# A change to a kernel

A Trainium2 kernel in Tile. Each change is traced through the code before it is run; then its result is given, and at the end why.

## The inputs

From the reference program:

~~~python
D_MODEL = 1024
BATCH = 1
SEQ = 512
DEPTH = 2
HEAD_DIM = 64
N_HEADS_MOBA = 4
N_HEADS_FOX = 4
N_HEADS_MLA = 4
N_HEADS_DIL = 4
W_MOBA = N_HEADS_MOBA * HEAD_DIM
W_FOX = N_HEADS_FOX * HEAD_DIM
W_DIL = N_HEADS_DIL * HEAD_DIM
MOBA_BLOCK = 256
MOBA_TOPK = 3
MOBA_Q_CHUNK = 64
Q_BLOCK = 128
MLA_Q_RANK = 192
MLA_KV_RANK = 128
MLA_NOPE_DIM = 64
MLA_ROPE_DIM = 32
MLA_V_DIM = 64
MLA_Q_UP = N_HEADS_MLA * (MLA_NOPE_DIM + MLA_ROPE_DIM)
MLA_KV_UP = N_HEADS_MLA * (MLA_NOPE_DIM + MLA_V_DIM)
W_MLA = N_HEADS_MLA * MLA_V_DIM
DILATED_CONFIGS = ((128, 1), (512, 4), (2048, 16))
ROPE_THETA = 10000.0
RMS_EPS = 1e-6
D_FF = -(-8 * D_MODEL // (3 * 256)) * 256
IN_SIZES = (3 * W_MOBA, 3 * W_FOX, N_HEADS_FOX, MLA_Q_RANK, MLA_KV_RANK, MLA_ROPE_DIM, 3 * W_DIL)
D_IN = 3 * W_MOBA + 3 * W_FOX + N_HEADS_FOX + MLA_Q_RANK + MLA_KV_RANK + MLA_ROPE_DIM + 3 * W_DIL
MIX_WIDTH = W_MOBA + W_FOX + W_MLA + W_DIL
kernel_name = "hybrid_parallel_heads_decoder"
def setup_inputs(seed: int = 0) -> dict:
    key = jax.random.key(seed)
    ks = jax.random.split(key, 16)
    f32 = jnp.float32
    def nrm(k, shape, fan_in):
        return jax.random.normal(k, shape, f32) * (fan_in ** -0.5)
    def gain(k, dim):
        return 1.0 + 0.02 * jax.random.normal(k, (DEPTH, dim), f32)
    x = jax.random.normal(ks[0], (BATCH, SEQ, D_MODEL), f32)
    positions = jnp.broadcast_to(jnp.arange(SEQ, dtype=jnp.int32)[None, :], (BATCH, SEQ))
    return {
        "x": x,
        "positions": positions,
        "w_in": nrm(ks[1], (DEPTH, D_MODEL, D_IN), D_MODEL),
        "b_forget": 0.1 * jax.random.normal(ks[2], (DEPTH, N_HEADS_FOX), f32),
        "g_mla_q": gain(ks[3], MLA_Q_RANK),
        "w_mla_q_up": nrm(ks[4], (DEPTH, MLA_Q_RANK, MLA_Q_UP), MLA_Q_RANK),
        "g_mla_kv": gain(ks[5], MLA_KV_RANK),
        "w_mla_kv_up": nrm(ks[6], (DEPTH, MLA_KV_RANK, MLA_KV_UP), MLA_KV_RANK),
        "w_out": nrm(ks[7], (DEPTH, MIX_WIDTH, D_MODEL), MIX_WIDTH),
        "g_pre_mix": gain(ks[8], D_MODEL),
        "g_post_mix": gain(ks[9], D_MODEL),
        "w_gate": nrm(ks[10], (DEPTH, D_MODEL, D_FF), D_MODEL),
        "w_up": nrm(ks[11], (DEPTH, D_MODEL, D_FF), D_MODEL),
        "w_down": nrm(ks[12], (DEPTH, D_FF, D_MODEL), D_FF),
        "g_pre_ffn": gain(ks[13], D_MODEL),
        "g_post_ffn": gain(ks[14], D_MODEL),
    }
def setup_inputs(seed=0):
    import zlib
    import numpy as np
    out = dict(_drawn_inputs(seed))
    spreads = {}
    factors = {'g_mla_q': 8.0, 'g_mla_kv': 7.451, 'g_post_ffn': 3.47, 'b_forget': 6.057}
    for name, (base, spread) in spreads.items():
        noise = np.random.default_rng([zlib.crc32(name.encode()), seed]).standard_normal(out[name].shape)
        drawn = base * np.exp(spread * noise) if base else spread * noise
        out[name] = __import__('jax').numpy.asarray(drawn.astype(out[name].dtype))
    for name, factor in factors.items():
        out[name] = (out[name] * factor).astype(out[name].dtype)
    return out
~~~

## The kernel

This version passes the check below.

~~~python
import math
import numpy as np
import concourse.bass as bass
import concourse.tile as tile
from concourse import mybir
from concourse._compat import with_exitstack
F32 = mybir.dt.float32
F32R = mybir.dt.float32r
I32 = mybir.dt.int32
AF = mybir.ActivationFunctionType
ALU = mybir.AluOpType
PSUM = bass.MemoryType.PSUM
P = 128
S = 512
NT = S // P
D = 1024
KD = D // P
FF = 2816
KF = FF // P
EPS = 1e-6
NEG = -1e30
C_MOBA, C_FOX, C_LAT, C_DIL = 0, 768, 1536, 1892
N_LAT = 356
NR, NTMP, NPART, WRAW, WSPL = 12, 5, 3, 5, 6
PRW = P * NT * (NT + 1) // 2
SHARE_MIX, SHARE_HEADS, SHARE_FFN = 4, 10, 2
L_CQ, L_CKV, L_KR = 4, 196, 324
K_ID, K_TRI, K_CAUSAL, K_DIL, K_SGN, K_FQ, K_FR = 0, 128, 256, 768, 1280, 1281, 1282
K_SEL = K_FR + 16
K_ROW = K_SEL + 4
K_ALL = K_ROW + 4
def _constants():
    c = np.zeros((P, K_ALL), np.float32)
    p = np.arange(P)
    c[:, K_ID:K_ID + P] = np.eye(P)
    c[:, K_TRI:K_TRI + P] = p[:, None] <= p[None, :]
    d = p[:, None] - np.arange(S)[None, :] + (S - P)
    c[:, K_CAUSAL:K_CAUSAL + S] = np.where(d >= 0, 0.0, NEG)
    m = (d <= 128).astype(int) + (d % 4 == 0) + (d % 16 == 0)
    c[:, K_DIL:K_DIL + S] = np.where((d >= 0) & (m > 0), np.log(np.maximum(m, 1)), NEG)
    c[:, K_SGN] = np.where(p % 64 < 32, -1.0, 1.0)
    c[:, K_FQ] = (10000.0 ** (-(p % 32) / 32.0)).astype(np.float32)
    c[:, K_FR:K_FR + 16] = (10000.0 ** (-np.arange(16) / 16.0)).astype(np.float32)
    r = np.arange(16)
    for o in (0, 32):
        c[o + r, K_SEL + r % 4] = 1.0
        c[o + r, K_ROW + r // 4] = -1.0
    return c
def _two_pi_parts():
    parts, rest = [], 2.0 * math.pi
    for _ in range(3):
        e = math.floor(math.log2(rest)) - 7
        v = math.floor(rest / 2.0 ** e) * 2.0 ** e
        parts.append(v)
        rest -= v
    parts.append(float(np.float32(rest)))
    return parts
def f32(ap):
    return ap.bitcast(F32)
@with_exitstack
def decoder(ctx, tc, x, positions, w_in, b_forget, g_mla_q, w_mla_q_up, g_mla_kv, w_mla_kv_up,
            w_out, g_pre_mix, g_post_mix, w_gate, w_up, w_down, g_pre_ffn, g_post_ffn, consts, out):
    nc = tc.nc
    depth = w_in.shape[0]
    keep = ctx.enter_context(tc.tile_pool(name="keep", bufs=1))
    wp = ctx.enter_context(tc.tile_pool(name="wp", bufs=1))
    small = ctx.enter_context(tc.tile_pool(name="small", bufs=8))
    ps_mm = ctx.enter_context(tc.tile_pool(name="ps_mm", bufs=3, space=PSUM))
    ps_s = ctx.enter_context(tc.tile_pool(name="ps_s", bufs=2, space=PSUM))
    ps_t = ctx.enter_context(tc.tile_pool(name="ps_t", bufs=2, space=PSUM))
    ps_o = ctx.enter_context(tc.tile_pool(name="ps_o", bufs=1, space=PSUM))
    def bank(pool, name):
        return pool.tile([P, 512], F32, name=name, tag=pool.name)
    scratch = ctx.enter_context(tc.tile_pool(name="scratch", bufs=1, space=bass.MemoryType.DRAM))
    x_mid = [scratch.tile([S, D], F32, name=f"x_mid{l}") for l in range(depth - 1)]
    def R(dt, name):
        return keep.tile([P, 512], dt, name=name, tag="ring", bufs=NR)
    def T(dt, name):
        return keep.tile([P, 512], dt, name=name, tag="temp", bufs=NTMP)
    def H(name):
        return keep.tile([P, 512], F32, name=name, tag="part", bufs=NPART)
    def slot(tag, dt, name):
        n = 6 if tag == "E" else 4
        return keep.tile([P, n, 512], dt, name=name, tag="slot" + tag)[:, 0:4, :]
    def load_x(l, t):
        xt = [R(F32, "xt") for _ in range(2)]
        src = x[0] if l == 0 else x_mid[l - 1]
        for c in range(2):
            nc.sync.dma_start(xt[c], src[t * P:(t + 1) * P, 512 * c:512 * c + 512])
        return xt
    cst = keep.tile([P, K_ALL], F32, name="cst")
    x0 = load_x(0, 0)
    nc.scalar.dma_start(cst[:, K_ID:K_TRI], consts[:, K_ID:K_TRI])
    ident = cst[:, K_ID:K_ID + P]
    tri = cst[:, K_TRI:K_TRI + P]
    ones = keep.tile([P, P], F32, name="ones")
    nc.vector.memset(ones, 1.0)
    warm = small.tile([P, 1], F32, name="warm", tag="warm", bufs=1)
    nc.scalar.activation(warm, ones[:, 0:1], AF.Square)
    mhalf = keep.tile([P, 2], F32, name="mhalf")
    nc.vector.memset(mhalf, -0.5)
    cosT = keep.tile([P, S], F32, name="cosT")
    sinT = keep.tile([P, S], F32, name="sinT")
    cosN = keep.tile([P, NT, 16], F32, name="cosN")
    sinN = keep.tile([P, NT, 16], F32, name="sinN")
    ptb = [keep.tile([P, 512], F32R, name=f"ptb{i}") for i in range(2)]
    for z in ptb:
        nc.vector.memset(f32(z[:, 0:P]), 0.0)
    cpad = keep.tile([P, P], F32, name="cpad")
    nc.gpsimd.memset(cpad, 0.0)
    sel = keep.tile([P, 4], F32R, name="sel")
    def gain(src, l, queue=nc.scalar):
        g = [R(F32, "gain") for _ in range(2)]
        for c in range(2):
            queue.dma_start(g[c], src[l:l + 1, 512 * c:512 * c + 512].broadcast_to([P, 512]))
        return g
    chunk_no = [0]
    pool_share = [SHARE_MIX]
    def weights(src, shape, into=None):
        raw = wp.tile([P] + shape, F32, name="wraw", tag="wraw", bufs=WRAW)
        if into is None:
            hi = wp.tile([P] + shape, F32R, name="whi", tag="whi", bufs=WSPL)
            lo = wp.tile([P] + shape, F32R, name="wlo", tag="wlo", bufs=WSPL)
        else:
            hi, lo = into
        nc.sync.dma_start(raw, src)
        nc.scalar.copy(hi, raw)
        chunk_no[0] += 1
        if pool_share[0] and chunk_no[0] % pool_share[0] == 0:
            nc.gpsimd.tensor_tensor(lo, raw, f32(hi), op=ALU.subtract)
        else:
            nc.vector.tensor_tensor(lo, raw, f32(hi), op=ALU.subtract)
        return hi, lo
    def weights_twice(src, shape):
        raw = wp.tile([P] + shape, F32, name="wraw", tag="wraw", bufs=WRAW)
        hi = wp.tile([P] + shape, F32R, name="whi", tag="whi", bufs=WSPL)
        lo = wp.tile([P] + shape, F32R, name="wlo", tag="wlo", bufs=WSPL)
        for i in range(2):
            nc.sync.dma_start(raw[64 * i:64 * i + 64], src)
        nc.scalar.copy(hi, raw)
        nc.vector.tensor_tensor(lo[0:64], raw[0:64], f32(hi[0:64]), op=ALU.subtract)
        return hi, lo
    def w_cols(l, c0, n, k0, kn):
        return w_in[l, k0 * P:(k0 + kn) * P, c0:c0 + n].rearrange("(k p) c -> p k c", p=P)
    def weights_v(l, c0, i):
        return weights(w_cols(l, c0, 256, 2 * i, 2), [2, 256])
    last_mm = [None]
    def mm3(ps, a_hi, a_lo, b_hi, b_lo, start, stop):
        nc.tensor.matmul(ps, a_hi, b_hi, start=start, stop=False)
        nc.tensor.matmul(ps, a_hi, b_lo, start=False, stop=False)
        last_mm[0] = nc.tensor.matmul(ps, a_lo, b_hi, start=False, stop=stop)
    def pre_norm(t, xt, g, h):
        hn, r = norm_stats(xt)
        norm_scale(xt, g, hn, r)
        return norm_turn(t, norm_transpose(hn), h)
    def norm_stats(xt):
        ss = small.tile([P, 2], F32, name="ss", tag="ss")
        hn = [T(F32, "hn") for _ in range(2)]
        for j in range(2):
            square_mean(hn[j], xt[j], ss[:, j:j + 1])
        return hn, row_rstd(ss)
    def norm_scale(xt, g, hn, r):
        for j in range(2):
            nc.vector.scalar_tensor_tensor(hn[j], xt[j], r, g[j], op0=ALU.mult, op1=ALU.mult)
        return hn
    def norm_transpose(hn):
        pts = []
        for j in range(2):
            pt = bank(ps_t, "hnT")
            for k in range(4):
                nc.tensor.transpose(pt[:, k * P:(k + 1) * P], hn[j][:, k * P:(k + 1) * P], ident)
            pts.append(pt)
        return pts
    def norm_turn(t, pts, h):
        for j in range(2):
            v = pts[j].rearrange("p (k t) -> p k t", k=4)
            hi, lo = [h[i][j][:, :, t * P:(t + 1) * P] for i in range(2)]
            last = nc.scalar.copy(hi, v), nc.vector.tensor_tensor(lo, v, f32(hi), op=ALU.subtract)
        return last
    def square_mean(junk, src, ss):
        nc.scalar.activation(junk, src, AF.Square, scale=D ** -0.5, accum_out=ss)
    def row_rstd(ss):
        r = small.tile([P, 1], F32, name="rstd", tag="rstd")
        nc.gpsimd.tensor_scalar(r, ss[:, 0:1], ss[:, 1:2], EPS, op0=ALU.add, op1=ALU.add)
        nc.gpsimd.tensor_tensor(r, r, mhalf[:, 0:1], op=ALU.pow)
        return r
    def rope_tables():
        pos = T(F32, "pos")
        posn = small.tile([P, NT], F32, name="posn", tag="posn", bufs=1)
        posi = T(I32, "posi")
        posni = small.tile([P, NT], I32, name="posni", tag="posni", bufs=1)
        nc.scalar.dma_start(posi, positions[0:1, :].broadcast_to([P, S]))
        nc.scalar.dma_start(posni, positions.rearrange("o (t p) -> p (o t)", p=P))
        nc.vector.tensor_copy(pos, posi)
        nc.vector.tensor_copy(posn, posni)
        nc.vector.tensor_scalar(pos, pos, cst[:, K_FQ:K_FQ + 1], None, op0=ALU.mult)
        angn = small.tile([P, NT * 16], F32, name="angn", tag="angn", bufs=1)
        for t in range(NT):
            nc.vector.tensor_scalar(angn[:, 16 * t:16 * (t + 1)], cst[:, K_FR:K_FR + 16], posn[:, t:t + 1], None, op0=ALU.mult)
        kn = small.tile([P, NT * 16], F32, name="kn", tag="kn", bufs=1)
        magic = 1.5 * 2.0 ** 23
        pi = 3.1415925
        for ang, k, ct, st in ((angn, kn, cosN.rearrange("p t j -> p (t j)"), sinN.rearrange("p t j -> p (t j)")),
                               (pos, f32(posi), cosT, sinT)):
            nc.vector.tensor_scalar(k, ang, 1.0 / (2.0 * math.pi), magic, op0=ALU.mult, op1=ALU.add)
            nc.vector.tensor_scalar(k, k, magic, None, op0=ALU.subtract)
            for c in _two_pi_parts():
                nc.vector.scalar_tensor_tensor(ang, k, -c, ang, op0=ALU.mult, op1=ALU.add)
            nc.vector.tensor_scalar(ang, ang, pi, -pi, op0=ALU.min, op1=ALU.max)
            nc.vector.tensor_scalar(k, ang, -1.0, None, op0=ALU.mult)
            nc.vector.tensor_tensor(k, k, ang, op=ALU.max)
            nc.vector.tensor_scalar(k, k, -1.0, math.pi / 2.0, op0=ALU.mult, op1=ALU.add)
            nc.scalar.activation(ct, k, AF.Sin)
            nc.scalar.activation(st, ang, AF.Sin)
        nc.vector.tensor_scalar(sinT, sinT, cst[:, K_SGN:K_SGN + 1], None, op0=ALU.mult)
    def mixing(l, h_in, in_slots, out_slots, w_first):
        def hh(k, ts=slice(0, S)):
            return h_in[0][k // 4][:, k % 4, ts]
        def hl(k, ts=slice(0, S)):
            return h_in[1][k // 4][:, k % 4, ts]
        mix = {}
        def proj_v(c0, tag):
            w = []
            vt = new_v(tag)
            def fetch():
                w.extend(w_first if w_first and c0 == C_FOX + 512 else [weights_v(l, c0, i) for i in range(4)])
            def step(t):
                ps = bank(ps_mm, "ps_v")
                ts = slice(t * P, (t + 1) * P)
                for k in range(KD):
                    hi, lo = w[k // 2]
                    mm3(ps[:, 0:256], hh(k, ts), hl(k, ts), hi[:, k % 2, :], lo[:, k % 2, :], k == 0, k == KD - 1)
                    yield 0.33
                put_v(vt, t, ps[:, 0:256].rearrange("p (a b d) -> p a b d", a=2, b=2))
            return vt, [(None if t else fetch, lambda t=t: step(t), 2.6) for t in range(NT)]
        def new_v(tag):
            return slot(tag, F32R, "v").rearrange("p t (c d) -> p t c d", d=64)
        def put_v(vt, t, src):
            v = vt[:, t].rearrange("p (a c) d -> p a c d", a=2)
            hi, lo = v[:, :, 0:4:3, :], v[:, :, 1:3, :]
            nc.scalar.copy(hi, src)
            nc.vector.tensor_tensor(lo, src, f32(hi), op=ALU.subtract)
        def fetch_T(c0):
            return [weights(w_cols(l, c0, P, 4 * i, 4), [4, P]) for i in range(2)]
        def proj_T(w):
            ps = bank(ps_mm, "ps_qk")
            for i in range(2):
                hi, lo = w[i]
                for j in range(4):
                    k = 4 * i + j
                    mm3(ps, hi[:, j, :], lo[:, j, :], hh(k), hl(k), k == 0, k == KD - 1)
                    yield 0.65
            return ps
        def rope(ps, scale):
            a = T(F32, "rope_a")
            b = T(F32, "rope_b")
            nc.scalar.mul(a, ps, scale)
            for i in range(4):
                o = i ^ 1
                nc.sync.dma_start(b[32 * o:32 * o + 32, :], a[32 * i:32 * i + 32, :])
            nc.vector.tensor_tensor(a, a, cosT, op=ALU.mult)
            nc.gpsimd.tensor_tensor(b, b, sinT, op=ALU.mult)
            nc.vector.tensor_tensor(a, a, b, op=ALU.add)
            return a
        def q_pair(src, scale):
            r = []
            for i in range(2):
                q = R(F32R, "q_stk")
                own, oth = slice(64 * i, 64 * i + 64), slice(64 - 64 * i, 128 - 64 * i)
                nc.scalar.mul(q[own], src[own], scale)
                nc.vector.scalar_tensor_tensor(q[oth], src[own], scale, f32(q[own]), op0=ALU.mult, op1=ALU.subtract)
                r.append(q)
            return r
        def k_pair(src):
            r = []
            kl = R(F32R, "kl_stk")
            for i in range(2):
                kh = R(F32R, "kh_stk")
                own, oth = slice(64 * i, 64 * i + 64), slice(64 - 64 * i, 128 - 64 * i)
                nc.scalar.copy(kh[own], src[own])
                nc.scalar.copy(kh[oth], src[own])
                nc.vector.tensor_tensor(kl[own], src[own], f32(kh[own]), op=ALU.subtract)
                r.append((kh, kl[own]))
            return r
        def proj_qk(c0, rotary):
            passes = {}
            q = {}
            w = {}
            def fetch(j):
                w[j] = fetch_T(c0 + P * (2 * (j % 2) + j // 2))
            def step_q(i):
                ps = yield from proj_T(w[2 * i])
                q[i] = q_pair(rope(ps, 0.125), 1.0) if rotary else q_pair(ps, 0.125)
            def step_k(i):
                ps = yield from proj_T(w[2 * i + 1])
                for j, (kh, kl) in enumerate(k_pair(rope(ps, 1.0) if rotary else ps)):
                    passes[2 * i + j] = [(q[i][j], kh), (q[i][j][64 * j:64 * j + 64], kl)]
            return passes, [(lambda j=j: fetch(j), lambda j=j: (step_k if j % 2 else step_q)(j // 2), 5.2) for j in range(4)]
        units_done = [0]
        half_mix = {}
        fox_add = {}
        def attention(e0, tag, passes, vt, bias, spans, outer, more=None):
            units = [(h, sp) for sp in spans for h in range(4)] if outer else [(h, sp) for h in range(4) for sp in spans]
            return [(attend(e0, tag, h, sp[0], sp[1], passes, vt, bias, more), sum(sp) * (sp[1] - sp[0]) + sp[1], lambda h=h: h in passes)
                    for h, sp in units]
        def run(steps):
            for fetch, go, _ in steps:
                if fetch:
                    fetch()
                for _ in go():
                    pass
        def weave(parts):
            steps = [st for _, fill in parts for st in fill]
            def stream():
                for fetch, go, _ in steps:
                    if fetch:
                        fetch()
                    yield from go()
            work = stream()
            owed = [0.0]
            def spend(cost):
                owed[0] += cost
                while owed[0] > 0:
                    got = next(work, None)
                    if got is None:
                        owed[0] = 0.0
                        return
                    owed[0] -= got
            plan = []
            for units, fill in parts:
                rate = sum(f[2] for f in fill) / sum(u[1] for u in units)
                plan += [(gen, rate * weight, ready) for gen, weight, ready in units]
            def begin(i):
                while not plan[i][2]():
                    owed[0] -= next(work)
                next(plan[i][0])
            begin(0)
            for i, (gen, cost, _) in enumerate(plan):
                if i + 1 < len(plan):
                    begin(i + 1)
                for _ in gen:
                    spend(cost / 2)
            spend(1e9)
        def attend(e0, tag, h, qa, qb, passes, vt, bias, more):
            neg = small.tile([P, NT], F32, name="neg", tag="neg", bufs=3)
            e = e0 + h // 2
            nq = qb - qa
            den = small.tile([P, nq], F32, name="den", tag="den", bufs=4)
            pr = keep.tile([P, PRW], F32, name="pr", tag="pr", bufs=2)
            offs = {}
            off = 0
            for qt in range(qa, qb):
                nk = (qt + 1) * P
                ps = bank(ps_s, "ps_s")
                w = max(256, nk)
                terms = passes[h] + ([more[h]] if more else [])
                n = len(terms)
                for i, (a, b) in enumerate(terms):
                    nc.tensor.matmul(ps[:, 0:w], a if a.shape[-1] == P else a[:, qt * P:(qt + 1) * P], b[:, 0:w],
                                     start=i == 0, stop=i == n - 1)
                p = pr[:, off:off + nk]
                nc.vector.tensor_tensor_reduce(p, ps[:, 0:nk], bias(h, qt, p), scale=-1.0, scalar=3e38,
                                               op0=ALU.add, op1=ALU.min, accum_out=neg[:, qt:qt + 1])
                nc.scalar.activation(p, p, AF.Exp, bias=neg[:, qt:qt + 1], scale=-1.0, accum_out=den[:, qt - qa:qt - qa + 1])
                offs[qt] = off
                off += nk
            nc.vector.reciprocal(den, den)
            for qt in range(qa, qb):
                p = pr[:, offs[qt]:offs[qt] + (qt + 1) * P]
                nc.gpsimd.tensor_scalar(p, p, den[:, qt - qa:qt - qa + 1], 1.0, op0=ALU.mult, op1=ALU.mult)
            yield
            ncol = (qb - qa) * P
            po = bank(ps_o, "ps_o")
            ops = {}
            def turn(blocks, hi, lo):
                pt = bank(ps_t, "pT")
                for i, (kt, qt) in enumerate(blocks):
                    nc.tensor.transpose(pt[:, i * P:(i + 1) * P], pr[:, offs[qt] + kt * P:offs[qt] + (kt + 1) * P], ident)
                n = len(blocks) * P
                nc.scalar.copy(hi, pt[:, 0:n])
                nc.vector.tensor_tensor(lo, pt[:, 0:n], f32(hi), op=ALU.subtract)
            def weigh(kt):
                mh, ml, o = ops[kt]
                v = vt[:, kt, 2 * h:2 * h + 2, :].rearrange("p a d -> p (a d)")
                nc.tensor.matmul(o, v, mh, start=kt == 0, stop=False)
                nc.tensor.matmul(o, v, ml, start=False, stop=kt == qb - 1)
            def turn_last():
                hi, lo = ptb
                turn([(qb - 1, qb - 1), (qb - 2, qb - 2), (qb - 2, qb - 1)], hi[:, P:512], lo[:, P:512])
                o = po[:, ncol - 256:ncol]
                ops[qb - 1] = (hi[:, 0:256], lo[:, 0:256], o)
                ops[qb - 2] = (hi[:, 256:512], lo[:, 256:512], o)
            units_done[0] += 1
            bufs = [[pta[:, 2 * j + i, :] for i in range(2)] for j in range(2)]
            if nq == 4:
                for kt in (0, 1):
                    n = (4 - kt) * P
                    hi, lo = [z[:, 0:n] for z in bufs[kt]]
                    turn([(kt, qt) for qt in range(kt, 4)], hi, lo)
                    ops[kt] = (hi, lo, po[:, kt * P:512])
            elif qa > 0:
                hi, lo = bufs[units_done[0] % 2]
                turn([(kt, qt) for kt in (0, 1) for qt in (qa, qa + 1)], hi, lo)
                for kt in (0, 1):
                    ops[kt] = (hi[:, 256 * kt:256 * kt + 256], lo[:, 256 * kt:256 * kt + 256], po[:, 0:ncol])
            if nq == 2:
                turn_last()
            yield
            if nq == 4:
                turn_last()
            if qb > 2:
                weigh(0)
                weigh(1)
                yield
            for kt in range(qb - 2, qb):
                weigh(kt)
            cols = slice(qa * P, qb * P)
            own, oth = slice(64 * (h % 2), 64 * (h % 2) + 64), slice(64 - 64 * (h % 2), 128 - 64 * (h % 2))
            if h % 2 == 0:
                half_mix[e, qa] = (H("mixf"), H("mixt"))
            mf, mt = half_mix[e, qa]
            nc.scalar.copy(mt[own, 0:ncol], po[oth, 0:ncol])
            nc.vector.tensor_tensor(mf[own, 0:ncol], po[own, 0:ncol], mt[own, 0:ncol], op=ALU.add)
            if h % 2 == 1:
                if e0 not in mix:
                    m = slot(tag, F32R, "mix")
                    for i in range(2):
                        mix[e0 + i] = (m[:, 2 * i, :], m[:, 2 * i + 1, :])
                mh, ml = mix[e]
                nc.scalar.copy(mh[:, cols], mf[:, 0:ncol])
                nc.gpsimd.tensor_tensor(ml[:, cols], mf[:, 0:ncol], f32(mh[:, cols]), op=ALU.subtract)
        def window(col):
            return lambda h, qt, tmp: cst[:, col + (NT - 1 - qt) * P:col + S]
        vt_fox, steps = proj_v(C_FOX + 512, out_slots[0])
        latq = slot(out_slots[3], F32, "lat")
        lat = [latq[:, t, :] for t in range(NT)]
        steps[0][0]()
        lat_hi = keep.tile([P, KD, N_LAT], F32R, name="lat_hi", tag="slotE")
        lat_lo = [slot(s, F32R, "lat_lo") for s in out_slots[1:3]]
        wl = [weights(w_in[l, k * P:(k + 1) * P, C_LAT:C_LAT + N_LAT], [N_LAT],
                      into=(lat_hi[:, k, :], lat_lo[k // 4][:, k % 4, 0:N_LAT])) for k in range(KD)]
        for t in range(NT):
            for _ in steps[t][1]():
                pass
            ps = bank(ps_mm, "ps_lat")
            ts = slice(t * P, (t + 1) * P)
            for k in range(KD):
                mm3(ps[:, 0:N_LAT], hh(k, ts), hl(k, ts), *wl[k], k == 0, k == KD - 1)
            nc.scalar.copy(lat[t][:, 0:N_LAT], ps[:, 0:N_LAT])
        fox_passes, fox_qk = proj_qk(C_FOX, False)
        run(fox_qk[:1])
        if l == 0:
            with tc.issue_after(normed[0].ins):
                nc.scalar.dma_start(cst[:, K_TRI:], consts[:, K_TRI:])
            nc.vector.tensor_copy(sel, cst[:, K_SEL:K_SEL + 4])
        bf = small.tile([P, 4], F32, name="bf", tag="bf", bufs=1)
        nc.sync.dma_start(bf, b_forget[l:l + 1, :].broadcast_to([P, 4]))
        fg = small.tile([P, NT, 4], F32, name="fg", tag="fg", bufs=1)
        ab = small.tile([P, NT, 4], F32, name="ab", tag="fab", bufs=1)
        ex = small.tile([P, NT, 4], F32, name="ex", tag="fex", bufs=1)
        up = small.tile([P, NT, 4], F32, name="up", tag="fup", bufs=1)
        for t in range(NT):
            nc.vector.tensor_tensor(fg[:, t, :], lat[t][:, 0:4], bf, op=ALU.add)
        nc.vector.tensor_scalar(ab, fg, -1.0, None, op0=ALU.mult)
        nc.vector.tensor_tensor(ab, ab, fg, op=ALU.min)
        nc.scalar.activation(ex, ab, AF.Exp)
        nc.vector.tensor_scalar(up, ex, 1.0, None, op0=ALU.add)
        nc.vector.tensor_scalar(ab, up, -1.0, None, op0=ALU.add)
        nc.vector.tensor_tensor(ex, ex, ab, op=ALU.subtract)
        nc.scalar.activation(ab, up, AF.Ln)
        nc.vector.reciprocal(up, up)
        nc.vector.tensor_tensor(ex, ex, up, op=ALU.mult)
        nc.vector.tensor_tensor(ab, ab, ex, op=ALU.add)
        nc.vector.tensor_scalar(fg, fg, 0.0, None, op0=ALU.min)
        nc.vector.tensor_tensor(fg, fg, ab, op=ALU.subtract)
        if l == 0:
            with tc.issue_after(normed[0].ins), tc.issue_after(normed[1].ins):
                rope_tables()
        gq = keep.tile([P, 192], F32, name="gq", tag="gq", bufs=1)
        gkv = keep.tile([P, P], F32, name="gkv", tag="gkv", bufs=1)
        nc.sync.dma_start(gq, g_mla_q[l:l + 1, :].broadcast_to([P, 192]))
        nc.sync.dma_start(gkv, g_mla_kv[l:l + 1, :].broadcast_to([P, P]))
        jk = T(F32, "jk")
        pq0, pq1 = bank(ps_t, "cq0T"), bank(ps_t, "cq1T")
        pkv = bank(ps_s, "ckvT")
        for t in range(NT):
            ss = small.tile([P, 2], F32, name="ss2", tag="ss2")
            zq, zkv = lat[t][:, L_CQ:L_CKV], lat[t][:, L_CKV:L_KR]
            nc.scalar.activation(jk[:, 0:192], zq, AF.Square, accum_out=ss[:, 0:1])
            nc.scalar.activation(jk[:, 192:320], zkv, AF.Square, accum_out=ss[:, 1:2])
            r = small.tile([P, 2], F32, name="r2", tag="r2")
            nc.gpsimd.tensor_scalar(r[:, 0:1], ss[:, 0:1], 1.0 / 192, EPS, op0=ALU.mult, op1=ALU.add)
            nc.gpsimd.tensor_scalar(r[:, 1:2], ss[:, 1:2], 1.0 / 128, EPS, op0=ALU.mult, op1=ALU.add)
            nc.gpsimd.tensor_tensor(r, r, mhalf, op=ALU.pow)
            nc.vector.scalar_tensor_tensor(zq, zq, r[:, 0:1], gq, op0=ALU.mult, op1=ALU.mult)
            nc.vector.scalar_tensor_tensor(zkv, zkv, r[:, 1:2], gkv, op0=ALU.mult, op1=ALU.mult)
            ts = slice(t * P, (t + 1) * P)
            nc.tensor.transpose(pq0[:, ts], lat[t][:, L_CQ:L_CQ + P], ident)
            nc.tensor.transpose(pq1[0:64, ts], lat[t][:, L_CQ + P:L_CKV], ident)
            nc.tensor.transpose(pkv[:, ts], zkv, ident)
        def split(src, rows=P):
            hi, lo = R(F32R, "sp_hi"), R(F32R, "sp_lo")
            nc.scalar.copy(hi[0:rows], src)
            nc.vector.tensor_tensor(lo[0:rows], src, f32(hi[0:rows]), op=ALU.subtract)
            return hi[0:rows], lo[0:rows]
        q0, kvT = split(pq0), split(pkv)
        q1 = R(F32R, "q1_stk")
        nc.scalar.copy(q1[0:64], pq1[0:64])
        nc.vector.tensor_tensor(q1[64:128], pq1[0:64], f32(q1[0:64]), op=ALU.subtract)
        run(fox_qk[1:2])
        wq0 = weights(w_mla_q_up[l, 0:P, :], [384])
        wq1 = weights_twice(w_mla_q_up[l, P:192, :], [384])
        wkv = weights(w_mla_kv_up[l], [512])
        nat = keep.tile([P, 8, 4, 96], F32, name="nat", tag="slotE")
        qn = [nat[:, t] for t in range(NT)]
        kn = [nat[:, NT + t] for t in range(NT)]
        vt_mla = new_v(out_slots[1])
        def rope_nat(x1, x2, c, s, o1, o2, t1):
            nc.vector.tensor_tensor(o1, x1, c, op=ALU.mult)
            nc.vector.tensor_tensor(t1, x2, s, op=ALU.mult)
            nc.vector.tensor_tensor(o1, o1, t1, op=ALU.subtract)
            nc.vector.tensor_tensor(o2, x2, c, op=ALU.mult)
            nc.vector.tensor_tensor(t1, x1, s, op=ALU.mult)
            nc.vector.tensor_tensor(o2, o2, t1, op=ALU.add)
        rk = small.tile([P, NT, 32], F32, name="rk", tag="rk", bufs=1)
        t4 = small.tile([P, NT, 16], F32, name="t4", tag="t4", bufs=1)
        kr = latq[:, :, L_KR:N_LAT]
        rope_nat(kr[:, :, 0:16], kr[:, :, 16:32], cosN, sinN, rk[:, :, 0:16], rk[:, :, 16:32], t4)
        for t in range(NT):
            ts = slice(t * P, (t + 1) * P)
            ps = bank(ps_mm, "ps_qup")
            mm3(ps[:, 0:384], q0[0][:, ts], q0[1][:, ts], wq0[0], wq0[1], True, False)
            nc.tensor.matmul(ps[:, 0:384], q1[:, ts], wq1[0], start=False, stop=False)
            nc.tensor.matmul(ps[:, 0:384], q1[0:64, ts], wq1[1][0:64], start=False, stop=True)
            qr = small.tile([P, 4, 32], F32, name="qr", tag="qr", bufs=2)
            t1 = small.tile([P, 4, 16], F32, name="t1", tag="t1", bufs=2)
            pv = ps[:, 0:384].rearrange("p (h d) -> p h d", h=4)
            nc.scalar.mul(qn[t][:, :, 0:64], pv[:, :, 0:64], 96.0 ** -0.5)
            nc.scalar.mul(qr, pv[:, :, 64:96], 96.0 ** -0.5)
            rope_nat(qr[:, :, 0:16], qr[:, :, 16:32], cosN[:, t, None, :].to_broadcast([P, 4, 16]),
                     sinN[:, t, None, :].to_broadcast([P, 4, 16]), qn[t][:, :, 64:80], qn[t][:, :, 80:96], t1)
            ps = bank(ps_mm, "ps_kvup")
            mm3(ps, kvT[0][:, ts], kvT[1][:, ts], wkv[0], wkv[1], True, True)
            kv = ps.rearrange("p (h c d) -> p h c d", h=4, c=2)
            nc.scalar.copy(kn[t][:, :, 0:64], kv[:, :, 0, :])
            put_v(vt_mla, t, ps.rearrange("p (a b c d) -> p a b c d", a=2, b=2, c=2)[:, :, :, 1, :])
            nc.vector.tensor_copy(kn[t][:, :, 64:96], rk[:, t, None, :].to_broadcast([P, 4, 32]))
        pta = slot(out_slots[3], F32R, "pta")
        mla_passes = {}
        def mla_head(h):
            qk = []
            for src in (qn, kn):
                pt = bank(ps_t, "natT")
                for t in range(NT):
                    nc.tensor.transpose(pt[0:96, t * P:(t + 1) * P], src[t][:, h, :], ident)
                qk.append(split(pt[0:96], 96))
            (qh, ql), (kh, kl) = qk
            mla_passes[h] = [(qh, kh), (ql, kh), (qh, kl)]
            yield 0.9
        heads = [(None, lambda h=h: mla_head(h), 0.9) for h in range(4)]
        vt_moba, v_moba = proj_v(C_MOBA + 512, out_slots[2])
        moba_passes, moba_qk = proj_qk(C_MOBA, True)
        dil_passes, dil_qk = proj_qk(C_DIL, True)
        psc = bank(ps_s, "ps_cum")
        fgs = fg.rearrange("p t h -> p (t h)")
        for u in range(NT):
            nc.tensor.matmul(psc[:, 4 * u:16], ones if u else tri, fgs[:, 0:16 - 4 * u], start=u == 0, stop=u == NT - 1)
        chi = small.tile([P, 16], F32R, name="chi", tag="chi", bufs=1)
        nc.vector.tensor_copy(chi, psc[:, 0:16])
        nc.vector.tensor_copy(cpad[:, 0:16], f32(chi))
        nc.vector.tensor_tensor(cpad[:, 32:48], psc[:, 0:16], f32(chi), op=ALU.subtract)
        pct = bank(ps_t, "cumT")
        nc.tensor.transpose(pct[:, 0:P], cpad, ident)
        crow = T(F32R, "crow")
        nc.vector.tensor_tensor(crow.rearrange("p (t q) -> p t q", q=P), pct[:, None, 0:P].to_broadcast([P, NT, P]),
                                cst[:, K_ROW:K_ROW + 4, None].to_broadcast([P, NT, P]), op=ALU.mult)
        for h in range(4):
            fox_add[h] = (sel[:, h:h + 1].to_broadcast([P, P]), crow)
        run(heads[:1])
        vt_dil, v_dil = proj_v(C_DIL + 512, "E")
        causal = window(K_CAUSAL)
        early, late = [2, 3, 4, 5, 0, 1], [6, 7]
        wo = {}
        xt = []
        gains = []
        h2 = []
        park = {}
        def fetch_early(c):
            room = [None] * len(early)
            if c == 0:
                q = [slot(out_slots[i], F32R, "wearly") for i in (0, 1)]
                room = [(a[:, 2 * i, :], a[:, 2 * i + 1, :]) for a in q for i in range(2)] + [None] * 2
            for e, into in zip(early, room):
                wo[e, c] = weights(w_out[l, e * P:(e + 1) * P, 512 * c:512 * c + 512], [512], into=into)
        def fetch_late(c):
            q = slot(in_slots[1 + 2 * c], F32R, "wlate")
            for i, e in enumerate(late):
                wo[e, c] = weights(w_out[l, e * P:(e + 1) * P, 512 * c:512 * c + 512], [512],
                                   into=(q[:, 2 * i, :], q[:, 2 * i + 1, :]))
        def project(t, c, es):
            ts = slice(t * P, (t + 1) * P)
            ps = bank(ps_mm, "ps_out")
            for i, e in enumerate(es):
                mm3(ps, mix[e][0][:, ts], mix[e][1][:, ts], *wo[e, c], i == 0, i == len(es) - 1)
                yield 0.65
            return ps
        def parked(t, c):
            if c == 0:
                if not park:
                    park["q"] = slot(in_slots[2], F32, "park")
                park[t, c] = park["q"][:, t, :]
            else:
                park[t, c] = keep.tile([P, PRW], F32, name="park", tag="pr", bufs=2)[:, 0:512]
            return park[t, c]
        def step_first(t, c, es):
            ps = yield from project(t, c, es)
            nc.scalar.copy(parked(t, c), ps)
        def close(t, ys):
            ss = small.tile([P, 2], F32, name="ssp", tag="ssp")
            for c in range(2):
                jk = T(F32, "jk2")
                square_mean(jk, ys[c], ss[:, c:c + 1])
                nc.vector.tensor_tensor(park[t, c], ys[c], gains[0][c], op=ALU.mult)
            r = row_rstd(ss)
            for c in range(2):
                nc.vector.scalar_tensor_tensor(xt[t][c], park[t, c], r, xt[t][c], op0=ALU.mult, op1=ALU.add)
            hn, r = norm_stats(xt[t])
            norm_scale(xt[t], gains[1], hn, r)
            def turn(behind):
                with tc.issue_after(behind.ins):
                    norm_turn(t, norm_transpose(hn), h2)
            turns.append(turn)
        turns = []
        def prepare():
            gains.extend([gain(g_post_mix, l), gain(g_pre_ffn, l)])
            xt.extend(load_x(l, t) for t in range(NT))
            h2.extend(new_h(out_slots))
            fetch_early(1)
        def step_last(t):
            ps = yield from project(t, 1, early + late)
            parked(t, 1)
            close(t, [park[t, 0], ps])
        def step_close(t):
            for c in range(2):
                ps = yield from project(t, c, late)
                nc.vector.tensor_tensor(park[t, c], ps, park[t, c], op=ALU.add)
            close(t, [park[t, 0], park[t, 1]])
        def fetch_first():
            fetch_late(0)
            fetch_late(1)
        fox = attention(2, "M0", fox_passes, vt_fox, causal, [(0, NT)], False, fox_add)
        mla = attention(4, "M1", mla_passes, vt_mla, causal, [(0, NT)], False)
        moba = attention(0, "M2", moba_passes, vt_moba, causal, [(0, NT)], False)
        dil = attention(6, in_slots[0], dil_passes, vt_dil, window(K_DIL), [(0, 2), (2, 4)], True)
        pool_share[0] = SHARE_HEADS
        weave([(fox, fox_qk[2:] + v_moba + heads[1:]),
               (mla, moba_qk[:2] + v_dil),
               (moba, moba_qk[2:] + dil_qk[:1] + [(lambda: fetch_early(0), lambda: iter(()), 0)] + dil_qk[1:]),
               (dil[0:4], [(fetch_first, lambda: step_first(2, 0, early), 3.9), (None, lambda: step_first(3, 0, early), 3.9)]),
               (dil[4:8], [(None, lambda: step_first(0, 0, early + late), 5.2), (None, lambda: step_first(1, 0, early + late), 5.2),
                           (prepare, lambda: step_last(0), 5.2), (None, lambda: step_last(1), 5.2),
                           (None, lambda: step_first(2, 1, early), 5.1)])])
        run([(None, lambda: step_first(3, 1, early), 0)])
        turns[0](last_mm[0])
        run([(None, lambda: step_close(2), 0)])
        turns[1](last_mm[0])
        run([(None, lambda: step_close(3), 0)])
        return xt, h2, turns[2:]
    def ffn(l, xt, h, turns, f_slots, after):
        fq = []
        for tag in f_slots + ["M0", "M1"]:
            q = slot(tag, F32, "f")
            fq += [q[:, i, :] for i in range(4)]
        def w_of(src, j, into=(None, None)):
            cs = slice(j * P, (j + 1) * P)
            return [weights(src[l, 4 * i * P:4 * (i + 1) * P, cs].rearrange("(k p) c -> p k c", p=P), [4, P], into=into[i])
                    for i in range(2)]
        def block(ps, w, hs):
            for k in range(KD):
                hi, lo = w[k // 4]
                mm3(ps[:, hs], hi[:, k % 4, :], lo[:, k % 4, :], h[0][k // 4][:, k % 4, hs], h[1][k // 4][:, k % 4, hs],
                    k == 0, k == KD - 1)
        pool_share[0] = SHARE_FFN
        room = keep.tile([P, 6, 512], F32R, name="w_half", tag="slotE")
        room = [room[:, i, :].rearrange("p (k c) -> p k c", c=P) for i in range(4)]
        halves = [(bank(ps_mm, "ps_g"), w_of(w_gate, 0)), (bank(ps_mm, "ps_u"), w_of(w_up, 0)),
                  (bank(ps_mm, "ps_g"), w_of(w_gate, 1)), (bank(ps_o, "ps_u"), w_of(w_up, 1, (room[0:2], room[2:4])))]
        for hs in (slice(0, 256), slice(256, 512)):
            for i, (ps, w) in enumerate(halves):
                block(ps, w, hs)
                if i % 2 == 1 and turns:
                    turns.pop(0)(last_mm[0])
        pool_share[0] = 0
        for j in range(KF):
            if j < 2:
                (pg, _), (pu, _) = halves[2 * j:2 * j + 2]
            else:
                wg, pg = w_of(w_gate, j), bank(ps_mm, "ps_g")
                block(pg, wg, slice(0, 512))
                wu, pu = w_of(w_up, j), bank(ps_mm, "ps_u")
                block(pu, wu, slice(0, 512))
            f = fq[j]
            nc.scalar.activation(f, pg, AF.Silu)
            nc.vector.tensor_tensor(f, f, pu, op=ALU.mult)
        tail = 4
        gpost = gain(g_post_ffn, l)
        acc = [[bank(p, "ps_d") for p in ps] for ps in ((ps_t, ps_t), (ps_s, ps_s), (ps_mm, ps_mm), (ps_mm, ps_o))]
        def load(j, into=None, w_into=(None, None)):
            fh, fl = into or (T(F32R, "fh"), T(F32R, "fl"))
            nc.scalar.copy(fh, fq[j])
            nc.vector.tensor_tensor(fl, fq[j], f32(fh), op=ALU.subtract)
            return fh, fl, [weights(w_down[l, j * P:(j + 1) * P, 512 * c:512 * c + 512], [512], into=w_into[c]) for c in range(2)]
        def step(t, j, fh, fl, w, cs=(0, 1)):
            ts = slice(t * P, (t + 1) * P)
            for c in cs:
                mm3(acc[t][c], fh[:, ts], fl[:, ts], w[c][0], w[c][1], j == 0, j == KF - 1)
        for j in range(KF - tail):
            ops = load(j)
            for t in range(NT):
                step(t, j, *ops)
        room = [q[:, i, :] for tag in ("M2", f_slots[0], f_slots[3]) for q in [slot(tag, F32R, "tail")] for i in range(4)]
        ops = [load(KF - tail + i, room[2 * i:2 * i + 2], (room[8:10], room[10:12]) if i == tail - 1 else (None, None))
               for i in range(tail)]
        for t in range(NT):
            for c in range(2):
                for i in range(tail):
                    step(t, KF - tail + i, *ops[i], cs=(c,))
            y = [R(F32, "y") for _ in range(2)]
            ss = small.tile([P, 2], F32, name="ssp", tag="ssp")
            for c in range(2):
                jk = T(F32, "jk3")
                square_mean(jk, acc[t][c], ss[:, c:c + 1])
                nc.vector.tensor_tensor(y[c], acc[t][c], gpost[c], op=ALU.mult)
            r = row_rstd(ss)
            for c in range(2):
                nc.vector.scalar_tensor_tensor(xt[t][c], y[c], r, xt[t][c], op0=ALU.mult, op1=ALU.add)
            after(t)
    def new_h(slots):
        tiles = [slot(s, F32R, "h") for s in slots]
        return (tiles[0:2], tiles[2:4])
    set_a, set_b = ["0", "1", "2", "3"], ["4", "5", "6", "7"]
    g = gain(g_pre_mix, 0, nc.sync)
    h = new_h(set_a)
    xt = {0: x0}
    w_first = []
    with tc.manual_schedule(engines={mybir.EngineType.Activation, mybir.EngineType.DVE, mybir.EngineType.Pool}):
        st, tr = {}, {}
        for o in "s0 a0 w0 w1 t0 s1 w2 w3 a1 s2 t1 a2 s3 t2 a3 t3".split():
            t = int(o[1])
            if o[0] == "s":
                if t:
                    xt[t] = load_x(0, t)
                st[t] = norm_stats(xt[t])
            elif o[0] == "a":
                tr[t] = norm_transpose(norm_scale(xt[t], g, *st[t]))
            elif o[0] == "w":
                w_first.append(weights_v(0, C_FOX + 512, t))
            else:
                normed = norm_turn(t, tr[t], h)
    for l in range(depth):
        pool_share[0] = SHARE_MIX
        xt, h, turns = mixing(l, h, set_a, set_b, w_first if l == 0 else None)
        nxt = []
        def after(t):
            dst = out[0] if l + 1 == depth else x_mid[l]
            for c in range(2):
                nc.sync.dma_start(dst[t * P:(t + 1) * P, 512 * c:512 * c + 512], xt[t][c])
            if l + 1 < depth:
                if not nxt:
                    nxt.append(gain(g_pre_mix, l + 1))
                    nxt.append(new_h(set_b))
                pre_norm(t, xt[t], nxt[0], nxt[1])
        ffn(l, xt, h, turns, set_a, after)
        if nxt:
            h = nxt[1]
        set_a, set_b = set_b, set_a
_INS = ["x", "positions", "w_in", "b_forget", "g_mla_q", "w_mla_q_up", "g_mla_kv", "w_mla_kv_up", "w_out",
        "g_pre_mix", "g_post_mix", "w_gate", "w_up", "w_down", "g_pre_ffn", "g_post_ffn"]
def kernel(**inputs):
    import concourse.bacc as bacc
    from concourse.bass_utils import run_bass_kernel_spmd
    nc = bacc.Bacc("TRN2", target_bir_lowering=False, num_devices=1)
    arrays, args = {}, []
    named = [(n, np.ascontiguousarray(inputs[n])) for n in _INS] + [("consts", _constants())]
    for name, a in named:
        arrays[f"in_{name}_dram"] = a
        args.append(nc.dram_tensor(f"in_{name}_dram", a.shape, mybir.dt.from_np(a.dtype), kind="ExternalInput").ap())
    o = nc.dram_tensor("out_0_dram", (1, S, D), F32, kind="ExternalOutput").ap()
    with tile.TileContext(nc) as tc:
        decoder(tc, *args, o)
    r = run_bass_kernel_spmd(nc, [arrays], core_ids=[0])
    return r.results[0]["out_0_dram"]
~~~

## The check

Each version is built for the chip and then run in the instruction-level simulator with its race detector on. The run must end, and the outputs must be finite and agree with the reference within bounds. A version can fail by a data race, a semaphore race, a deadlock, NaN or inf, wrong values, a read of memory that it has not written, or a refusal by the build. The simulator fills memory that was never written with NaN and refuses most reads of bytes that still belong to an earlier tile. Tile gives a tile its slot at its first write; tiles of one tag take their slots in the order in which the code first writes them, while other ready work may be reordered; a deadlock over slots is found when the kernel is built.

## Change 1, to the kernel above

~~~diff
--- before.py
+++ after.py
@@ -21,7 +21,8 @@
 NEG = -1e30
 C_MOBA, C_FOX, C_LAT, C_DIL = 0, 768, 1536, 1892
 N_LAT = 356
-NR, NTMP, NPART, WRAW, WSPL = 12, 5, 3, 5, 6
+NR, NTMP, NPART, WRAW, WSPL = 10, 5, 2, 5, 6
+NKL = 2
 PRW = P * NT * (NT + 1) // 2
 SHARE_MIX, SHARE_HEADS, SHARE_FFN = 4, 10, 2
 L_CQ, L_CKV, L_KR = 4, 196, 324
@@ -106,6 +107,11 @@
     ptb = [keep.tile([P, 512], F32R, name=f"ptb{i}") for i in range(2)]
     for z in ptb:
         nc.vector.memset(f32(z[:, 0:P]), 0.0)
+    klz = [[keep.tile([P, 512], F32R, name=f"klz{i}{j}") for j in range(NKL)] for i in range(2)]
+    klz_turn = [0]
+    for i in range(2):
+        for z in klz[i]:
+            nc.gpsimd.memset(f32(z[64 - 64 * i:128 - 64 * i]), 0.0)
     cpad = keep.tile([P, P], F32, name="cpad")
     nc.gpsimd.memset(cpad, 0.0)
     sel = keep.tile([P, 4], F32R, name="sel")
@@ -257,7 +263,7 @@
             nc.scalar.mul(a, ps, scale)
             for i in range(4):
                 o = i ^ 1
-                nc.sync.dma_start(b[32 * o:32 * o + 32, :], a[32 * i:32 * i + 32, :])
+                nc.scalar.dma_start(b[32 * o:32 * o + 32, :], a[32 * i:32 * i + 32, :])
             nc.vector.tensor_tensor(a, a, cosT, op=ALU.mult)
             nc.gpsimd.tensor_tensor(b, b, sinT, op=ALU.mult)
             nc.vector.tensor_tensor(a, a, b, op=ALU.add)
@@ -273,14 +279,16 @@
             return r
         def k_pair(src):
             r = []
-            kl = R(F32R, "kl_stk")
+            turn = klz_turn[0] % NKL
+            klz_turn[0] += 1
             for i in range(2):
                 kh = R(F32R, "kh_stk")
+                kl = klz[i][turn]
                 own, oth = slice(64 * i, 64 * i + 64), slice(64 - 64 * i, 128 - 64 * i)
                 nc.scalar.copy(kh[own], src[own])
                 nc.scalar.copy(kh[oth], src[own])
                 nc.vector.tensor_tensor(kl[own], src[own], f32(kh[own]), op=ALU.subtract)
-                r.append((kh, kl[own]))
+                r.append((kh, kl))
             return r
         def proj_qk(c0, rotary):
             passes = {}
@@ -294,7 +302,7 @@
             def step_k(i):
                 ps = yield from proj_T(w[2 * i + 1])
                 for j, (kh, kl) in enumerate(k_pair(rope(ps, 1.0) if rotary else ps)):
-                    passes[2 * i + j] = [(q[i][j], kh), (q[i][j][64 * j:64 * j + 64], kl)]
+                    passes[2 * i + j] = [(q[i][j], kh), (q[i][j], kl)]
             return passes, [(lambda j=j: fetch(j), lambda j=j: (step_k if j % 2 else step_q)(j // 2), 5.2) for j in range(4)]
         units_done = [0]
         half_mix = {}
~~~

### Trace

1. The hunks, in order.
 - Constants: `NR` goes from 12 to 10 (tag "ring"), `NPART` from 3 to 2 (tag "part"), and `NKL = 2` is new.
 - Setup: four F32R tiles `klz[i][j]` of [128, 512], with one 64-row half of each cleared by a GpSimd memset.
 - `rope`: four swap DMAs move from `nc.sync` to `nc.scalar`.
 - `k_pair`: the low part of K leaves the ring for `klz[i][turn]`, and the whole tile is returned.
 - `step_k`: the second pass becomes full `q[i][j]` against full `kl`, with K=128.

2. Space. Per partition, in bytes:
 - ring 20480, temp 10240, part 4096, slots 11*8192 + 12288 = 102400, pr 10240, klz 8192;
 - cst 5248, ones 512, mhalf 32, cosT and sinT 4096, cosN and sinN 512, ptb 4096, cpad 512, sel 32, gq and gkv 1280;
 - wp 10240 + 12288 + 12288 = 34816.

 The sum is 206784. The `small` pool, at 32-byte granularity, adds about 4768 (the largest are qr 1024, rk 512 and t1 512). The total is about 211552. The Trainium skill's SBUF page gives about 208 KiB usable, which is 212992. It fits, by roughly 1.4 KiB.

3. Are the zero halves of `klz` the right ones? For i=0 the memset covers rows 64:128 and `kl[own]` writes 0:64. For i=1 it covers 0:64 and the write covers 64:128. `q[own]` holds the high part and `q[oth]` the remainder, so q times `klz` gives q_hi·k_lo plus remainder times 0. That equals the old half-height product. Both halves have a writer before any read, the memset and the subtract. The memset goes through `f32(...)` into SBUF, which GpSimd can write.

4. Can `klz` reuse destroy values still wanted? Each layer calls `k_pair` six times: fox 0,1, moba 0,1, dil 0,1 with turns 0,1,0,1,0,1.
 - Moba's turn 0 is emitted in the MLA part, after all fox scores.
 - Dil's turn 0 completes near fill cost 20.8 of 31.2 in the moba part, at 7.8 per unit, so during unit 10. The scores of moba heads 0 and 1 were emitted by `begin(9)`, at unit 8.
 - Dil's turn 1 falls in unit 12, after `begin(11)` emitted moba head 3.

 Every overwrite follows its readers in code order, and Tile orders write after read. The suspicion closes.

5. `rope` on the ACT queue. The Trainium skill says a plain DMA from ACT is HWDGE, like one from SP. `a` is read by the DMA and then multiplied in place, and Tile tracks that. Nothing is lost.

6. "part" with two slots. `half_mix[e, qa] = (H("mixf"), H("mixt"))` is made at even h and last read at odd h by the copy to `mh` and the subtract to `ml`. Units finish one after another, and in the dilated list heads 0 to 3 of one span precede the next span. Only one pair is live at a time, so two slots suffice.

7. Ring, start of the kernel: `x0` and the other three row blocks take 8 tiles, and the gain takes 2. That is 10, which just fits. Next, fox q 2, `split(pq0)` 2, `split(pkv)` 2, q1 1 and fox kh 2 make 9.

8. Ring, fox into MLA. Heads 1 to 3 are filled during unit 3, after `begin(4)` has read head 0. They want 12 tiles, against 10 slots. Does head 3's `kh`/`kl` lock up? Its slots come from head 1, whose readers are the scores in `begin(5)`. Those need `ps_s` banks and a `pr` slot from fox head 3, and neither depends on head 3 of MLA. One `ps_t` bank stays held meanwhile, but the second is free. This is a delay, provided the scheduler takes that ready work. Later, MLA heads 2 and 3 (8) plus moba q (2) make 10.

9. Ring, `prepare`. It writes `gains` (4) and then `xt` (8), 12 tiles. With 10 slots, gains plus `xt[0..2]` fill the ring, and `xt[3]` waits. `close(3)` reads `gains[0]` in `park[t, c], ys[c], gains[0][c]`, which needs no `xt[3]`. So `gains[0]` can be released, and `xt[3]` takes its two slots. `gains[1]` is released after `norm_scale(xt[3], gains[1], ...)`. This stage too is tight but not cyclic.

10. Ring, end of `ffn`. `gpost = gain(g_post_ffn, l)` takes 2 tiles, after `gains[1]` goes. All eight `xt` tiles are live: each `xt[t][c]` is read and rewritten by `scalar_tensor_tensor(xt[t][c], y[c], r, xt[t][c], ...)`, then stored by `after(t)`. That makes 8 + 2 = 10, so the ring is full.
 Then at t=0 comes `y = [R(F32, "y") for _ in range(2)]`, first written by `tensor_tensor(y[c], acc[t][c], gpost[c], op=ALU.mult)`. It needs two more slots; with NR = 12 the count was exactly 8 + 2 + 2.

11. Can any holder release before `y` at t=0 is written?
 - `xt[0]` is released only after its update, which reads `y[0]` and `y[1]`.
 - `xt[1]` to `xt[3]` are released only after their own updates, which read later `y` tiles. Those are first written after the t=0 ones, since one tag keeps code order.
 - `gpost` is released only after the multiply for t=3, which writes the fourth `y` pair.

 Could `gpost` be placed later than `y`? No: it is read by the write of `y`, and it comes earlier in the tag's order. Could reordering help, as in steps 8 and 9? No: every release path runs through the blocked write itself. The wait is circular on any schedule.

12. Does something fail sooner? Steps 2 to 7 closed on their counts, and steps 8 and 9 leave a way forward. The removal of `kl_stk` frees ring slots during attention, but not in the FFN tail, where no K tile was ever live. The first layer's tail already asks for 12 ring slots and has 10. The forecast is a deadlock over slots, found at the build's scheduling.

Verdict before the run: it deadlocks (chance of passing: 4 in 100).

### Result

The version deadlocked.

~~~text
DeadlockException: Deadlock detected!
Tile y_5823 (needed by I-5828, InstTensorTensor from kernel.py::741) is waiting for a slot of tag 'ring' of pool 'keep' (bufs=10); all of that tag's slots are held by gain_5012, gain_5013, xt_2877, xt_2878, xt_2881, xt_2882, xt_2885, xt_2886, xt_2889, xt_2890.
Tile whi_6469 (needed by I-6472, InstTensorCopy from kernel.py::133) is waiting for a slot of tag 'whi' (without tag= or offset=, a tile's tag is its name) of pool 'wp' (bufs=6); all of that tag's slots are held by whi_6066, whi_6072, whi_6078, whi_6084, whi_6337, whi_6343.
Tile wraw_6750 (needed by I-6753, InstDMACopy from kernel.py::132) is waiting for a slot of tag 'wraw' (without tag= or offset=, a tile's tag is its name) of pool 'wp' (bufs=5); all of that tag's slots are held by wraw_6468, wraw_6474, wraw_6513, wraw_6519, wraw_6526.
If the tiles on a line above must be live at the same time, raise bufs= for their tag or give some of them another tag.
  line 797, in kernel: with tile.TileContext(nc) as tc:
~~~

## Trying a fix

Steps 10 and 11 found this fault. The message's ten holders of `ring` are their eight `xt` and two `gpost` tiles (gain_5012, gain_5013); y_5823 is the blocked `y`. `NR` at 10 set it off. A repair can supply two slots outside the full ring: tag `part` is idle there.

~~~diff
--- before.py
+++ after.py
@@ -734,5 +734,5 @@
                 for i in range(tail):
                     step(t, KF - tail + i, *ops[i], cs=(c,))
-            y = [R(F32, "y") for _ in range(2)]
+            y = [H("y") for _ in range(2)]
             ss = small.tile([P, 2], F32, name="ssp", tag="ssp")
             for c in range(2):
~~~

`part` has two slots of the same shape, idle after attention; each `y` pair leaves them at its `xt` update. Space is unchanged. The new risk is layer 0's `nxt` gain, which finds the ring full until the multiply for t=3 frees `gpost`. That multiply needs neither that gain nor a further `temp` slot: `hn` of t=0 and 1 holds four of five, and the fifth serves `jk3` of t=2. The scheduler must run it ahead of the waiting norms. Chance of passing: 86 in 100.

The patched version deadlocked.

~~~text
DeadlockException: Deadlock detected!
Tile gain_5839 (needed by I-5841, InstDMACopy from kernel.py::121) is waiting for a slot of tag 'ring' of pool 'keep' (bufs=10); all of that tag's slots are held by gain_5012, gain_5013, xt_2877, xt_2878, xt_2881, xt_2882, xt_2885, xt_2886, xt_2889, xt_2890.
Tile hn_5977 (needed by I-5979, InstActivation from kernel.py::187) is waiting for a slot of tag 'temp' of pool 'keep' (bufs=5); all of that tag's slots are held by hn_5848, hn_5849, hn_5912, hn_5913, hn_5976.
Tile whi_6469 (needed by I-6472, InstTensorCopy from kernel.py::133) is waiting for a slot of tag 'whi' (without tag= or offset=, a tile's tag is its name) of pool 'wp' (bufs=6); all of that tag's slots are held by whi_6066, whi_6072, whi_6078, whi_6084, whi_6337, whi_6343.
[cut]
~~~

### A second try, on top of the first

The first try's cause was right, but its patch fell short: `y` now gets slots, yet gain_5839, layer 1's `g_pre_mix` in `nxt`, finds `ring` held by eight `xt` and two `gpost` tiles (gain_5012, gain_5013). The second line shows `temp` full: `hn` of t=0 and 1, plus one of t=2; hn_5977 waits. All three norms need that gain. The later lines are cut. The likely missed link is `acc[3]`: Tile orders two engines' accesses to one bank, so the t=3 multiply waits for `square_mean`, whose `jk3` comes after hn_5977 in `temp`. Hence `gpost` never frees its slots. A repair must supply two ring slots before t=3. Tag `pr` is idle in the tail, and its 1280 columns hold the whole gain of 1024.

~~~diff
--- before.py
+++ after.py
@@ -712,5 +712,7 @@
             nc.vector.tensor_tensor(f, f, pu, op=ALU.mult)
         tail = 4
-        gpost = gain(g_post_ffn, l)
+        gp = keep.tile([P, PRW], F32, name="gpost", tag="pr", bufs=2)
+        nc.scalar.dma_start(gp[:, 0:D], g_post_ffn[l:l + 1, :].broadcast_to([P, D]))
+        gpost = [gp[:, 512 * c:512 * c + 512] for c in range(2)]
         acc = [[bank(p, "ps_d") for p in ps] for ps in ((ps_t, ps_t), (ps_s, ps_s), (ps_mm, ps_mm), (ps_mm, ps_o))]
         def load(j, into=None, w_into=(None, None)):
~~~

The ring then holds eight `xt` and two `nxt` gain tiles, exactly 10, so the norm of t=0 can run, free its `hn` pair, and let the later `jk3` and `hn` follow. `gpost` waits only for a `park` tile in `pr`, released by `close` before the tail, and is gone after t=3, ahead of layer 1's need for both slots. Space stays equal. The remaining risk is a tight place in layer 1 or a fault that the build hid. Chance of passing: 86 in 100.

The patched version passed the check.

The pass confirms ten ring slots with `y` in `part` and `gpost` in `pr`; it was not run on a chip. The patch cures the fault for the check and keeps the change, giving up some freedom: `gpost` waits for `park` and occupies a `pr` slot. Whether `y` could stay in the ring was not tested. The second cause's "must supply two ring slots" is too strong: by the code, moving `jk3` off `temp` would also let `gpost` go. Its bank link is an inference that no printed line confirms.

## Why change 1 failed

The rule, from the message and the check, is that a tile waits at its first write until a slot of its tag is released. Before the change, `NR = 12` gave the first `y` pair its slots beside `xt` and `gpost`. Once that pair was read by the `xt` updates, its slots passed to the `nxt` gain.

The first patch showed a second fault. With `y` outside the ring, no early release is left for that gain, although `pre_norm` of t=0 needs it. The wait probably closes over two more rules. Tiles of one tag are first written in code order, so `jk3` of t=3 queues behind the stalled `hn` tiles. Tile also orders two engines' accesses to one PSUM bank, so the last `gpost` multiply follows `square_mean` on `acc[3]`. With `gpost` in `pr`, the gain has its slots and this circle does not form.

On a chip. The build stops while the instructions are being ordered, so no program exists and nothing reaches a chip.

The trace in hindsight. Steps 10 and 11 decided the first fault, and they hold.

Recounted: 206784 + 4768 = 211552 bytes, about 1,200 below the limit of about 212,800; the patched version leaves the sum as it was. Moba's fill of 31.2 over four units is 7.8 each, and dil's turn 0 ends at 20.8, in unit 10.

The ring demands of 12 in steps 8 and 9 were closed as delays, in step 8 on the proviso that the scheduler takes the ready work. The patched version passed with ten slots, so that doubt is settled.

The trace named no second fault. It stopped at the first `y` write and did not count the `nxt` gain that `after(0)` asks for in layer 0. The first try did see that gain, but its forecast that the t=3 multiply could run without another `temp` slot was refuted by the deadlock.

To carry over. When a tag's slot count is cut, even where one user of it was removed, recount the live tiles at every stage that shares the tag, here the `ffn` tail, and check whether any holder can release without the write that is waiting. After moving one tile out, recount for the next tile of the tag, and follow its wait through the other tags and the PSUM banks.
